# Rebalancing the decode-state matmuls over the PE tiles in `prep`, with a GpSimd evacuation path, and moving the chain's `Z` update to GpSimd

A Trainium2 kernel in Tile, reviewed for correctness before it was run.

## The reference

~~~python
import math
import jax, jax.numpy as jnp
from jax import lax
import numpy as np
D_MODEL = 2048
BATCH = 1
SEQ = 256
DEPTH = 1
DEC_BATCH = 8
DEC_SEQ = 1
PAST_LEN = 2048
PAGE_SIZE = 128
HEAD_DIM = 64
ATT_WIDTH = D_MODEL // 2
N_Q_HEADS = ATT_WIDTH // HEAD_DIM
N_KV_HEADS = 4
GQA_GROUP = N_Q_HEADS // N_KV_HEADS
KV_WIDTH = N_KV_HEADS * HEAD_DIM
RWKV_WIDTH = D_MODEL - ATT_WIDTH
RWKV_HEADS = RWKV_WIDTH // HEAD_DIM
WINDOW = 128
BLOCK = 128
N_BUCKETS = 32
MAX_DISTANCE = 128
DECAY_LORA = 64
AAA_LORA = 64
GATE_LORA = 128
D_FF = 5504
ATT_COLS = ATT_WIDTH + 2 * KV_WIDTH
SHIFT_COLS = 3 * RWKV_WIDTH + DECAY_LORA + AAA_LORA + GATE_LORA
IN_COLS = ATT_COLS + SHIFT_COLS
RMS_EPS = 1e-5
GN_EPS = 64e-5
FFN_RES = 0.5
kernel_name = "hymba_swa_sink_rwkv7_macaron_step"
def rmsnorm(x, g):
    xf = x.astype(jnp.float32)
    y = xf * lax.rsqrt(jnp.mean(xf * xf, axis=-1, keepdims=True) + RMS_EPS)
    return (y * g.astype(jnp.float32)).astype(x.dtype)
def swiglu(x, wg, wu, wd):
    return (jax.nn.silu(x @ wg) * (x @ wu)) @ wd
def t5_bucket(dist):
    n = jnp.maximum(dist, 0)
    max_exact = N_BUCKETS // 2
    nf = jnp.maximum(n, 1).astype(jnp.float32)
    large = max_exact + (jnp.log(nf / max_exact) / math.log(MAX_DISTANCE / max_exact)
                         * (N_BUCKETS - max_exact)).astype(jnp.int32)
    large = jnp.minimum(large, N_BUCKETS - 1)
    return jnp.where(n < max_exact, n, large)
def sink_attention(q, k, v, dist, valid, rel_bias, sinks):
    bias = rel_bias.astype(jnp.float32)[t5_bucket(dist)]
    bias = jnp.transpose(bias, (2, 0, 1)).reshape(N_KV_HEADS, GQA_GROUP, *dist.shape)
    s = jnp.einsum('...qhgd,...khd->...hgqk', q, k).astype(jnp.float32) * (HEAD_DIM ** -0.5) + bias
    s = jnp.where(valid[..., None, None, :, :], s, -jnp.inf)
    sink = sinks.astype(jnp.float32).reshape(N_KV_HEADS, GQA_GROUP)[:, :, None, None]
    m = jnp.maximum(jnp.max(s, axis=-1, keepdims=True), sink)
    p = jnp.exp(s - m)
    denom = jnp.sum(p, axis=-1, keepdims=True) + jnp.exp(sink - m)
    return jnp.einsum('...hgqk,...khd->...qhgd', (p / denom).astype(v.dtype), v)
def swa_prompt(q, k, v, rel_bias, sinks):
    B, S = q.shape[:2]
    nb = S // BLOCK
    qb = q.reshape(B, nb, BLOCK, N_KV_HEADS, GQA_GROUP, HEAD_DIM)
    pad = ((0, 0), (BLOCK, 0), (0, 0), (0, 0))
    kp = jnp.pad(k, pad).reshape(B, nb + 1, BLOCK, N_KV_HEADS, HEAD_DIM)
    vp = jnp.pad(v, pad).reshape(B, nb + 1, BLOCK, N_KV_HEADS, HEAD_DIM)
    kc = jnp.concatenate([kp[:, :-1], kp[:, 1:]], axis=2)
    vc = jnp.concatenate([vp[:, :-1], vp[:, 1:]], axis=2)
    qi = jnp.arange(BLOCK)[:, None]
    kj = jnp.arange(2 * BLOCK)[None, :]
    dist = BLOCK + qi - kj
    blk = jnp.arange(nb)[:, None, None]
    valid = (dist >= 0) & (dist <= WINDOW) & ((blk > 0) | (kj >= BLOCK))
    o = sink_attention(qb, kc, vc, dist, valid, rel_bias, sinks)
    L = min(WINDOW, S)
    return o.reshape(B, S, ATT_WIDTH), k[:, S - L:], v[:, S - L:]
def swa_decode(q, k, v, k_buf, v_buf, rel_bias, sinks):
    B, T = q.shape[:2]
    L = k_buf.shape[1]
    kc = jnp.concatenate([k_buf.astype(k.dtype), k], axis=1)
    vc = jnp.concatenate([v_buf.astype(v.dtype), v], axis=1)
    qi = jnp.arange(T)[:, None]
    kj = jnp.arange(L + T)[None, :]
    dist = L + qi - kj
    valid = (dist >= 0) & (dist <= WINDOW)
    o = sink_attention(q.reshape(B, T, N_KV_HEADS, GQA_GROUP, HEAD_DIM), kc, vc, dist, valid, rel_bias, sinks)
    return o.reshape(B, T, ATT_WIDTH), kc[:, -L:], vc[:, -L:]
def wkv_scan(S0, r, logw, k, v, kk, a):
    xs = tuple(jnp.swapaxes(t, 0, 1) for t in (r, logw, k, v, kk, a))
    def step(S, inp):
        r_t, lw_t, k_t, v_t, kk_t, a_t = inp
        sa = jnp.einsum('bhij,bhj->bhi', S, -kk_t)
        S = (S * jnp.exp(lw_t)[:, :, None, :] + sa[..., None] * (kk_t * a_t)[:, :, None, :]
             + v_t[..., None] * k_t[:, :, None, :])
        return S, jnp.einsum('bhij,bhj->bhi', S, r_t)
    S, ys = lax.scan(step, S0.astype(jnp.float32), xs)
    return S, jnp.swapaxes(ys, 0, 1)
def rwkv_time_mix(proj, shift0, wkv0, mu, w0, w2, a0, a2, g2, k_k, k_a, r_k, ln_w, ln_b):
    f32 = jnp.float32
    B, T = proj.shape[:2]
    prev = jnp.concatenate([shift0[:, None].astype(proj.dtype), proj[:, :-1]], axis=1)
    xm = (proj + mu * (prev - proj)).astype(f32)
    o1, o2, o3 = RWKV_WIDTH, 2 * RWKV_WIDTH, 3 * RWKV_WIDTH
    o4, o5 = o3 + DECAY_LORA, o3 + DECAY_LORA + AAA_LORA
    r, k, v = xm[..., :o1], xm[..., o1:o2], xm[..., o2:o3]
    wl, al, gl = xm[..., o3:o4], xm[..., o4:o5], xm[..., o5:]
    w = -jax.nn.softplus(-(w0.astype(f32) + jnp.tanh(wl) @ w2.astype(f32))) - 0.5
    logw = -jnp.exp(w)
    a = jax.nn.sigmoid(a0.astype(f32) + al @ a2.astype(f32))
    g = jax.nn.sigmoid(gl) @ g2.astype(f32)
    kk = k * k_k.astype(f32)
    k = k * (1.0 + (a - 1.0) * k_a.astype(f32))
    hs = lambda t: t.reshape(B, T, RWKV_HEADS, HEAD_DIM)
    r, logw, k, v, kk, a = hs(r), hs(logw), hs(k), hs(v), hs(kk), hs(a)
    kk = kk / jnp.maximum(jnp.sqrt(jnp.sum(kk * kk, axis=-1, keepdims=True)), 1e-12)
    S, y = wkv_scan(wkv0, r, logw, k, v, kk, a)
    mean = jnp.mean(y, axis=-1, keepdims=True)
    var = jnp.mean((y - mean) ** 2, axis=-1, keepdims=True)
    yn = ((y - mean) * lax.rsqrt(var + GN_EPS)).reshape(B, T, RWKV_WIDTH) * ln_w.astype(f32) + ln_b.astype(f32)
    bonus = jnp.sum(r * k * r_k.astype(f32), axis=-1, keepdims=True) * v
    out = (yn + bonus.reshape(B, T, RWKV_WIDTH)) * g
    return out, proj[:, -1], S
def trunk_layer(x, attend, shift0, wkv0, lp):
    (n1, f1g, f1u, f1d, nm, w_in, sinks, mu, w0, w2, a0, a2, g2,
     k_k, k_a, r_k, ln_w, ln_b, w_out, n2, f2g, f2u, f2d) = lp
    B, T = x.shape[:2]
    x = x + FFN_RES * swiglu(rmsnorm(x, n1), f1g, f1u, f1d)
    h = rmsnorm(x, nm)
    proj = h @ w_in
    q = proj[..., :ATT_WIDTH].reshape(B, T, N_Q_HEADS, HEAD_DIM)
    k = proj[..., ATT_WIDTH:ATT_WIDTH + KV_WIDTH].reshape(B, T, N_KV_HEADS, HEAD_DIM)
    v = proj[..., ATT_WIDTH + KV_WIDTH:ATT_COLS].reshape(B, T, N_KV_HEADS, HEAD_DIM)
    o_att, k_buf, v_buf = attend(q, k, v, sinks)
    o_rwkv, shift, S = rwkv_time_mix(proj[..., ATT_COLS:], shift0, wkv0, mu, w0, w2, a0, a2, g2,
                                     k_k, k_a, r_k, ln_w, ln_b)
    mixed = jnp.concatenate([o_att, o_rwkv.astype(o_att.dtype)], axis=-1)
    x = x + mixed @ w_out
    x = x + FFN_RES * swiglu(rmsnorm(x, n2), f2g, f2u, f2d)
    return x, k_buf, v_buf, S, shift
def setup_inputs(seed: int = 0) -> dict:
    key = jax.random.key(seed)
    ks = jax.random.split(key, 32)
    f32 = jnp.float32
    nrm = lambda k, shape, s: s * jax.random.normal(k, shape, f32)
    L_win = min(WINDOW, PAST_LEN)
    ramp = (jnp.arange(RWKV_WIDTH, dtype=f32) / (RWKV_WIDTH - 1)) ** 0.85
    return {
        "x_prompt": nrm(ks[0], (BATCH, SEQ, D_MODEL), 1.0),
        "x_sample": nrm(ks[1], (DEC_BATCH, DEC_SEQ, D_MODEL), 1.0),
        "cache_k": nrm(ks[2], (DEPTH, DEC_BATCH, L_win, N_KV_HEADS, HEAD_DIM), 1.0),
        "cache_v": nrm(ks[3], (DEPTH, DEC_BATCH, L_win, N_KV_HEADS, HEAD_DIM), 1.0),
        "state_wkv": nrm(ks[4], (DEPTH, DEC_BATCH, RWKV_HEADS, HEAD_DIM, HEAD_DIM), 0.5),
        "state_shift": nrm(ks[5], (DEPTH, DEC_BATCH, SHIFT_COLS), 1.0),
        "rel_bias": nrm(ks[6], (N_BUCKETS, N_Q_HEADS), 0.5),
        "ffn1_norm": 1.0 + nrm(ks[7], (DEPTH, D_MODEL), 0.02),
        "ffn1_w_gate": nrm(ks[8], (DEPTH, D_MODEL, D_FF), D_MODEL ** -0.5),
        "ffn1_w_up": nrm(ks[9], (DEPTH, D_MODEL, D_FF), D_MODEL ** -0.5),
        "ffn1_w_down": nrm(ks[10], (DEPTH, D_FF, D_MODEL), D_FF ** -0.5),
        "mix_norm": 1.0 + nrm(ks[11], (DEPTH, D_MODEL), 0.02),
        "w_in": nrm(ks[12], (DEPTH, D_MODEL, IN_COLS), D_MODEL ** -0.5),
        "attn_sinks": nrm(ks[13], (DEPTH, N_Q_HEADS), 0.5),
        "shift_mu": jax.random.uniform(ks[14], (DEPTH, SHIFT_COLS), f32),
        "decay_w0": -6.0 + 5.0 * ramp[None, :] + nrm(ks[15], (DEPTH, RWKV_WIDTH), 0.05),
        "decay_w2": nrm(ks[16], (DEPTH, DECAY_LORA, RWKV_WIDTH), 0.1 * DECAY_LORA ** -0.5),
        "aaa_a0": nrm(ks[17], (DEPTH, RWKV_WIDTH), 0.1),
        "aaa_a2": nrm(ks[18], (DEPTH, AAA_LORA, RWKV_WIDTH), AAA_LORA ** -0.5),
        "gate_g2": nrm(ks[19], (DEPTH, GATE_LORA, RWKV_WIDTH), GATE_LORA ** -0.5),
        "key_k": 0.85 + nrm(ks[20], (DEPTH, RWKV_WIDTH), 0.02),
        "key_a": 1.0 + nrm(ks[21], (DEPTH, RWKV_WIDTH), 0.02),
        "bonus_r_k": nrm(ks[22], (DEPTH, RWKV_HEADS, HEAD_DIM), 0.1),
        "ln_x_w": 1.0 + nrm(ks[23], (DEPTH, RWKV_WIDTH), 0.02),
        "ln_x_b": nrm(ks[24], (DEPTH, RWKV_WIDTH), 0.02),
        "w_out": nrm(ks[25], (DEPTH, D_MODEL, D_MODEL), D_MODEL ** -0.5),
        "ffn2_norm": 1.0 + nrm(ks[26], (DEPTH, D_MODEL), 0.02),
        "ffn2_w_gate": nrm(ks[27], (DEPTH, D_MODEL, D_FF), D_MODEL ** -0.5),
        "ffn2_w_up": nrm(ks[28], (DEPTH, D_MODEL, D_FF), D_MODEL ** -0.5),
        "ffn2_w_down": nrm(ks[29], (DEPTH, D_FF, D_MODEL), D_FF ** -0.5),
        "final_norm": 1.0 + nrm(ks[30], (D_MODEL,), 0.02),
    }
def reference(x_prompt, x_sample, cache_k, cache_v, state_wkv, state_shift, rel_bias,
              ffn1_norm, ffn1_w_gate, ffn1_w_up, ffn1_w_down, mix_norm, w_in, attn_sinks,
              shift_mu, decay_w0, decay_w2, aaa_a0, aaa_a2, gate_g2, key_k, key_a, bonus_r_k,
              ln_x_w, ln_x_b, w_out, ffn2_norm, ffn2_w_gate, ffn2_w_up, ffn2_w_down, final_norm):
    xp, xs = x_prompt, x_sample
    B = x_prompt.shape[0]
    kp_l, vp_l, sp_l, shp_l = [], [], [], []
    ks_l, vs_l, ss_l, shs_l = [], [], [], []
    for l in range(DEPTH):
        lp = (ffn1_norm[l], ffn1_w_gate[l], ffn1_w_up[l], ffn1_w_down[l], mix_norm[l], w_in[l],
              attn_sinks[l], shift_mu[l], decay_w0[l], decay_w2[l], aaa_a0[l], aaa_a2[l], gate_g2[l],
              key_k[l], key_a[l], bonus_r_k[l], ln_x_w[l], ln_x_b[l], w_out[l],
              ffn2_norm[l], ffn2_w_gate[l], ffn2_w_up[l], ffn2_w_down[l])
        shift0 = jnp.zeros((B, SHIFT_COLS), x_prompt.dtype)
        wkv0 = jnp.zeros((B, RWKV_HEADS, HEAD_DIM, HEAD_DIM), jnp.float32)
        xp, kp, vp, sp, shp = trunk_layer(
            xp, lambda q, k, v, s: swa_prompt(q, k, v, rel_bias, s), shift0, wkv0, lp)
        xs, kd, vd, sd, shd = trunk_layer(
            xs, lambda q, k, v, s, l=l: swa_decode(q, k, v, cache_k[l], cache_v[l], rel_bias, s),
            state_shift[l], state_wkv[l], lp)
        kp_l.append(kp); vp_l.append(vp); sp_l.append(sp); shp_l.append(shp)
        ks_l.append(kd); vs_l.append(vd); ss_l.append(sd); shs_l.append(shd)
    y_prompt = rmsnorm(xp, final_norm)
    y_sample = rmsnorm(xs, final_norm)
    new_k_prompt = jnp.stack(kp_l, 0)
    new_v_prompt = jnp.stack(vp_l, 0)
    new_wkv_prompt = jnp.stack(sp_l, 0)
    new_shift_prompt = jnp.stack(shp_l, 0)
    new_k_sample = jnp.stack(ks_l, 0)
    new_v_sample = jnp.stack(vs_l, 0)
    new_wkv_sample = jnp.stack(ss_l, 0)
    new_shift_sample = jnp.stack(shs_l, 0)
    return (y_prompt, y_sample, new_k_prompt, new_v_prompt, new_wkv_prompt, new_shift_prompt,
            new_k_sample, new_v_sample, new_wkv_sample, new_shift_sample)
_drawn_inputs = setup_inputs
def setup_inputs(seed=0):
    import zlib
    import numpy as np
    out = dict(_drawn_inputs(seed))
    spreads = {}
    factors = {'ffn1_norm': 4.411,
     'attn_sinks': 199.236,
     'decay_w2': 8.0,
     'key_k': 27.502,
     'ln_x_w': 39.762,
     'ln_x_b': 38.82,
     'ffn2_norm': 7.82,
     'final_norm': 20.67,
     'rel_bias': 24.164,
     'bonus_r_k': 3.372}
    for name, (base, spread) in spreads.items():
        noise = np.random.default_rng([zlib.crc32(name.encode()), seed]).standard_normal(out[name].shape)
        drawn = base * np.exp(spread * noise) if base else spread * noise
        out[name] = __import__('jax').numpy.asarray(drawn.astype(out[name].dtype))
    for name, factor in factors.items():
        out[name] = (out[name] * factor).astype(out[name].dtype)
    return out
~~~

## The kernel before

This version passed the check below.

Parts that the change does not touch are left out, as marked.

~~~python
import math
from contextlib import ExitStack, nullcontext
import numpy as np
import concourse.bass as bass
import concourse.tile as tile
from concourse import mybir
F32 = mybir.dt.float32
F32R = mybir.dt.float32r
AF = mybir.ActivationFunctionType
ALU = mybir.AluOpType
AX = mybir.AxisListType
P = 128
NP = 256
NB = 8
T = NP + NB
D = 2048
KD = 16
FF = 5504
NF = 43
NPAIR = 8
NSH = 26
NIN = 38
HALF = (slice(0, 64), slice(64, 128))
PARTS = [8, 7, 7, 7, 7, 7]
BATCH = [2, 2, 2, 2]
CH, NRAW, NHL = 4, 6, 4
NACC, NM = 3, 5
NH, NQ, NT, NLD = 16, 8, 16, 6
ROW = 320
NWARM = 11
NGM, NKR, NUV, NTT, NBT = 10, 5, 3, 2, 5
LAG = (8, 8, 5, 8)
P1 = (1, 3, 1, 1)
P2 = (2, 4, 1, 1)
TURN = 4
HOP = 3
NSTEP = 3
DWAIT = (11, 13, 13, 7)
PW = (2, 1, 3, 3, 9)
PZ = (2, 4, 2, 4)
PX = (1, 2, 1, 1)
DL = 2
XA = 3
ROWS = ((0, 96), (96, 96), (192, 72))
ALPHA = math.exp(-0.5)
LKV = 26
SEQ = [('b', 0), ('b', 1), ('b', 2), ('kv', 0), ('kv', 1), ('kv', 2), ('kv', 3), ('q', 0), ('q', 1), ('q', 2), ('q', 3), ('b', 3), ('q', 4), ('q', 5), ('q', 6), ('q', 7)]
PASS = [[0, 1, 2, 3], [8, 9, 10, 11, 12, 13, 14, 15], [4, 5, 6, 7]]
VG1, VGM, VG2, VGF = 0, 16, 32, 48
VMU, VKK, VKA, VA0, VRK, VLW, VLB, VSK, VSD = 64, 90, 98, 106, 114, 122, 130, 138, 154
NVEC = 155
CID, CBO, CCM, CMK = 0, 128, 256, 384
def body(tc, I, O):
    nc = tc.nc
    V, A, G, TE, SP = nc.vector, nc.scalar, nc.gpsimd, nc.tensor, nc.sync
# ... lines 56 to 60 left out
    def tt(e, out, a, b, op):
        return e.tensor_tensor(out=out, in0=a, in1=b, op=op)
    def stt(out, a, s, b, op0, op1):
        return V.scalar_tensor_tensor(out=out, in0=a, scalar=s, in1=b, op0=op0, op1=op1)
    def ts(e, out, a, s1, op0, s2=None, op1=None):
        k = {} if op1 is None else dict(op1=op1)
        e.tensor_scalar(out=out, in0=a, scalar1=s1, scalar2=s2, op0=op0, **k)
    def act(out, in_, f, **k):
        return A.activation(out=out, in_=in_, func=f, **k)
    def bc(ap, shape):
        return ap.broadcast_to(list(shape))
    def mm(out, lhsT, rhs, start=True, stop=True, **k):
        return TE.matmul(out, lhsT, rhs, start=start, stop=stop, **k)
    def behind(i):
        tc.add_manual_dep(i.ins, big[0].ins.name, mybir.DependencyInfo(mybir.DependencyClass.NoSync, mybir.DependencyReason.SCHED_ONLY))
# ... lines 76 to 90 left out
    with ExitStack() as ctx:
        cp = ctx.enter_context(tc.tile_pool(name="cp", bufs=1))
        sp = ctx.enter_context(tc.tile_pool(name="sp", bufs=1))
        wp = ctx.enter_context(tc.tile_pool(name="wp", bufs=1))
        pp = ctx.enter_context(tc.tile_pool(name="pp", bufs=1, space=bass.MemoryType.PSUM))
        dp = ctx.enter_context(tc.tile_pool(name="dp", bufs=1, space=bass.MemoryType.DRAM))
        cur = [None]
        def blk(tag, n, dt=F32):
            t = sp.tile([P, n * ROW + (16 if tag == "e" else 0)], dt, tag=tag, bufs=1, name=uid(tag))
# ... lines 100 to 102 left out
        def tmp(shape=(P, T), dt=F32):
            pool, n = cur[0]
            return pool.tile(list(shape), dt, tag="t", bufs=n, name=uid("t"))
        def acc():
            return pp.tile([P, 512], F32, tag="acc", bufs=NACC, name=uid("acc"))
        def mp():
            return pp.tile([P, 512], F32, tag="m", bufs=NM, name=uid("m"))
        def chunk(src, n, e, ahead=True):
            w = n * P
            with tc.high_priority() if ahead else nullcontext():
                raw = wp.tile([P, CH * P], F32, tag="raw", bufs=NRAW, name=uid("raw"))
                hi = wp.tile([P, CH * P], F32R, tag="hi", bufs=NHL, name=uid("hi"))
                lo = wp.tile([P, CH * P], F32R, tag="lo", bufs=NHL, name=uid("lo"))
# ... lines 116 to 134 left out
        vec = cp.tile([P, NVEC], F32, name="vec")
        C = cp.tile([P, 512], F32, name="C")
        ss = cp.tile([P, NSH, NB], F32, name="ss")
        ones = cp.tile([P, P], F32, name="ones")
        G.memset(ones, 1.0)
        eps = cp.tile([P, 3], F32, name="eps")
# ... lines 141 to 196 left out
        def hblock(nf):
            h = cur[0][0].tile([P, max(PARTS), 2, ROW], F32R, tag="h", bufs=2, name=uid("h"))
            return [(h[:, k, 1, :T], h[:, k, 0, :T]) for k in reversed(range(nf))]
        def ffn(nrm, xr, gu, dn, nxt, load, begin=None, side=None, ready=None, end=None):
            rstd = None
            f0 = 0
            for pi, nf in enumerate(PARTS):
# ... lines 204 to 228 left out
                for f in range(f0 + n0 if first else f0, f0 + nf):
                    pgu = [acc(), acc()]
                    if first and f == n0:
                        sq = iter(range(KD))
                        def step():
                            for k in [x for _, x in zip(range(2), sq)]:
                                nrm.square(xr[k], k % 2, True)
                    else:
                        step = None
                    if begin and pi and copies:
# ... lines 239 to 247 left out
                    now = [late.pop()]
                    for _ in range(len(late) if last else min(len(late), 2 if first and f == n0 + 1 else 1)):
                        now.append(late.pop(0))
                    for j, pg, pu in now:
                        E = V if last else G
# ... lines 253 to 259 left out
                        hi, lo = hs[j - f0]
                        A.copy(hi, u)
                        tt(E, lo, u, hi.bitcast(F32), ALU.subtract)
                if pi == len(PARTS) - 1:
                    nrm.xs = None
                for o in range(KD):
                    ps = acc()
                    gemm(ps, dn[o, :, f0 * P:(f0 + nf) * P], hs)
                    if end and pi == len(PARTS) - 1 and o == KD - 1:
                        end(ps, xr[o])
                        continue
                    stt(xr[o], ps[:, :T], 0.5, xr[o], ALU.mult, ALU.add)
                    if pi == len(PARTS) - 1:
                        nxt(o)
                f0 += nf
        def first_ffn(n2):
# ... lines 276 to 281 left out
            with tc.tile_pool(name="f1", bufs=1) as fp:
                cur[0] = (fp, NH)
                x0 = fp.tile([P, KD + T], F32, name="x0")
# ... lines 285 to 290 left out
                for e, j0, j1 in ((A, 1, 2), (SP, 2, 4)):
                    xg = fp.tile([P, j1 - j0, T], F32, name=uid("x"))
                    e.dma_start(xg, I["xT"][:, j0:j1, :])
                    xr += [xg[:, j] for j in range(j1 - j0)]
                def more(q):
                    xg = fp.tile([P, 4, T], F32, tag="x", bufs=3, name=uid("x"))
# ... lines 297 to 299 left out
        def dec_state(fp, XR):
# ... lines 301 to 303 left out
            def bj(i):
                return bc(XR[:, i:i + 1, :], shp)
            for k in range(64 // n):
                r = slice(k * n, k * n + n)
                S, t1, t2 = (fp.tile(list(shp), F32, tag="sd", bufs=9, name=uid("sd")) for _ in range(3))
                SP.dma_start(S, I["st"][:, r, :])
                yield
                keep(tt(V, t1, bc(XR[:, 3, r].unsqueeze(2), shp), bj(4), ALU.mult))
                keep(tt(V, S, S, bj(1), ALU.mult))
                keep(tt(V, t2, bc(XR[:, 0, r].unsqueeze(2), shp), bj(2), ALU.mult))
                keep(tt(V, S, S, t2, ALU.subtract))
                keep(tt(V, S, S, t1, ALU.add))
                yield
                SP.dma_start(O["wkvs"][:, r, :], S)
        def mixing(n2, n3, XD, XR):
            with tc.tile_pool(name="mx", bufs=1) as mx:
                cur[0] = (mx, NT)
                return mixing_body(mx, n2, n3, XD, XR)
        def mixing_body(mx, n2, n3, XD, XR):
            def fix(shape, name):
                return mx.tile(list(shape), F32, name=name)
            def ring(shape, tag, bufs):
                return mx.tile(list(shape), F32, tag=tag, bufs=bufs, name=uid(tag))
# ... lines 327 to 335 left out
            shc = fix((P, NSH, NB + 1), "shc")
            wc = fix((P, NPAIR, 4), "wc")
            tw = fix((65, T), "tw")
            G.memset(tw[64:65, :], 1.0)
            rs = fix((P, T), "rs")
            PJ = [fix((P, 268), f"pj{i}") for i in range(3)]
# ... lines 342 to 349 left out
            less = fix((P, 8), "less")
            ts(V, less, half[:, 0:8], -1.0, ALU.mult, 1.0, ALU.add)
            mu = vec[:, VMU:VMU + NSH]
            ts(V, nmu, mu, -1.0, ALU.mult, 1.0, ALU.add)
            tt(V, ss, ss, bc(mu.unsqueeze(2), (P, NSH, NB)), ALU.mult)
            qd = fix((P, 2, NB, 4), "qd")
            nbat = len(BATCH)
            scr = [dp.tile([BATCH[b] * 16, 1024], F32, tag=f"sa{b}", name=f"sa{b}") for b in range(nbat)]
# ... lines 358 to 366 left out
            def shifted(t, d):
# ... lines 368 to 372 left out
                act(d[:, :NP], pj[:, 0:NP], AF.Copy, scale=vc(VMU + t))
                A.copy(d[:, NP:], ss[:, t, :])
                stt(d, pj[:, 1:1 + T], nmu[:, t:t + 1], d, ALU.mult, ALU.add)
                return d
            la, sgl = fix((P, T), "la"), fix((P, T), "sgl")
# ... lines 378 to 381 left out
            def prep(p, bt, k, xrr, xk, xv):
# ... lines 383 to 388 left out
                act(sg, zp[:, :T], AF.Tanh, scale=0.5)
                ts(G, sg, sg, 0.5, ALU.mult, 0.5, ALU.add)
                act(a, ap[:, :T], AF.Tanh, scale=0.5, bias=half[:, 8 + p:9 + p])
                kk, b = tmp(), tmp()
# ... lines 393 to 396 left out
                mm(nps[:, :T], bo, b)
                A.copy(b, nps[:, :T])
                ts(G, b, b, 1e-24, ALU.max)
                tt(G, b, b, bc(eps[:, 2:3], (P, T)), ALU.pow)
                W, Wi = tmp((P, 4, 65)), tmp((P, 4, 64))
                V.tensor_tensor_scan(Wi.rearrange("p c t -> p (c t)"), keep, sg[:, :NP], 0.0, ALU.mult, ALU.add)
                G.memset(W[:, :, 0:1], 1.0)
                act(W[:, :, 1:65], Wi, AF.Exp, scale=-ALPHA)
                act(Wi, Wi, AF.Exp, scale=ALPHA)
                tc.keep_in_program_order(act(XD[:, 1, p, :], sg[:, NP:T], AF.Exp, scale=-ALPHA))
                G.tensor_copy(wc[:, p, :], W[:, :, 64])
                yield from pause(PW[1])
                rk = tmp((P, T + 2 * NB))
                tt(V, b, b, kk, ALU.mult)
                stt(b, a, 1.0, b, ALU.add, ALU.mult)
                act(a, a, AF.Identity, scale=half[:, p:p + 1], bias=less[:, p:p + 1])
                kx = a
                tt(V, kx, a, xk, ALU.mult)
                stt(rk[:, :T], xrr, vc(VRK + p), kx, ALU.mult, ALU.mult)
                yield
                BK, KR = ring((P, 4, 3, 64), "bk", 2), ring((P, 3, 4, 64), "kr", NKR)
                bt.KR[k] = KR
                stt(KR[:, 0], c4(kk), -0.5, W[:, :, 0:64], ALU.mult, ALU.mult)
                tt(V, KR[:, 1], c4(xrr), W[:, :, 1:65], ALU.mult)
                s4 = (P, 4, 2, 64)
                tt(V, BK[:, :, 0:3:2, :], bc(c4(b).unsqueeze(2), s4), bc(Wi.unsqueeze(2), s4), ALU.mult)
                tt(V, BK[:, :, 1, :], c4(kx), Wi, ALU.mult)
                ts(G, XD[:, 6, p, :], kk[:, NP:T], 0.5, ALU.mult)
                for i, src in ((2, b), (3, xv), (4, kx), (5, xrr)):
                    G.tensor_copy(XD[:, i, p, :], src[:, NP:T])
                dq = rk[:, T:].rearrange("p (s b) -> p s b", s=2)
                tt(G, XD[:, 7, p, :], XD[:, 1, p, :], XD[:, 5, p, :], ALU.mult)
                tt(G, dq, XD[:, 2:5:2, p, :], bc(XD[:, 5:6, p, :], (P, 2, NB)), ALU.mult)
                vp = mp()
                for tb in range(2):
                    TE.transpose(vp[:, tb * P:(tb + 1) * P], xv[:, tb * P:(tb + 1) * P], ident)
                for e in range(2):
                    for h in range(2):
                        A.copy(bt.UV[HALF[1 - h], e:4:2, k, HALF[h]],
                               vp[HALF[e], :256].rearrange("p (c t) -> p c t", c=2)[:, :, HALF[h]])
                yield from pause(PW[2])
                bps = mp()
                mm(bps[:, :T + 2 * NB], bo, rk)
                bv = rk[:, :T]
                bt.bv[k] = bv
                tt(V, bv, bps[:, :T], xv, ALU.mult)
                A.copy(rk[:, T:], bps[:, T:T + 2 * NB])
                bt.near += 1
                yield from pause(PX[0])
                while bt.near < bt.n:
                    yield
                gps = [mp(), mp()]
                for c in range(4):
                    for h in range(2):
                        r = HALF[h]
                        mm(gps[h][:, c * P:(c + 1) * P], BK[r, c, h:h + 2, :], KR[r, 0:2, c, :])
                for h in range(2):
                    gm = ring((P, 4, P), "gm", NGM)
                    bt.Gm[k][h] = gm
                    tt(V, gm, gps[h].rearrange("p (c t) -> p c t", c=4), bc(msk.unsqueeze(1), (P, 4, P)), ALU.mult)
                    for blk in range(2):
                        x = blk * 32
                        SP.dma_start(
                            scr[bt.i].rearrange("(h b k c) (s t) -> h b k s c t", h=2, b=2, c=4, s=32)[h, blk, k],
                            gm[h * 64 + x:h * 64 + x + 32, :, x:x + 32])
                    if h:
                        st = [load(I["sT"][p, :, 4 * i:4 * i + 4], (P, 4, 64)) for i in range(2)]
                    yield
                kp = mp()
                for tb in range(2):
                    TE.transpose(kp[:, tb * P:(tb + 1) * P], KR[:, 0, 2 * tb:2 * tb + 2, :], ident)
                for e in range(2):
                    for h in range(2):
                        A.copy(KR[HALF[h], 0, e:4:2, :],
                               kp[HALF[e], :256].rearrange("p (c t) -> p c t", c=2)[:, :, HALF[h]])
                bp = mp()
                for c in range(4):
                    TE.transpose(bp[:, c * P:(c + 1) * P], BK[:, c, 0:2, :], ident)
                bp = bp.rearrange("p (c t) -> p c t", c=4)
                BT = ring((P, 4, P), "BT", NBT)
                A.copy(BT[:, :, HALF[0]], bp[:, :, HALF[0]])
                for h in range(2):
                    A.copy(BT[HALF[h], :, HALF[1]], bp[HALF[1 - h], :, HALF[1]])
                bt.BT[k] = BT
                yield from pause(PX[1])
                gv, dps = mp(), mp()
                for i in range(NB):
                    c, g = i // 2, i % 2
                    for h in range(2):
                        r, o = HALF[h], HALF[1 - h]
                        mm(dps[r, 2 * i:2 * i + 2], st[i // 4][r, i % 4, :], XD[r, 6:8, p, i])
                        if h == g:
                            mm(gv[r, c * 64:c * 64 + 64], bt.Gm[k][h][o, c, 0:64], bt.UV[o, c, k, r])
                A.copy(KR[:, 2], gv[:, :256].rearrange("p (c t) -> p c t", c=4))
                dv = dps[:, 0:16].rearrange("p (b s) -> p s b", s=2)
                A.copy(XD[:, 0, p, :], dv[:, 0])
                tt(G, dq, dq, XD[:, 0:4:3, p, :], ALU.mult)
                tt(V, dq[:, 0], dv[:, 1], dq[:, 0], ALU.subtract)
                tt(G, XD[:, 7, p, :], dq[:, 0], dq[:, 1], ALU.add)
                yield
                bt.left -= 1
            def newbatch(i):
                bt = Batch()
                n = BATCH[i]
                bt.i, bt.n, bt.left, bt.p0, bt.near = i, n, n, sum(BATCH[:i]), 0
                bt.KR, bt.bv = [None] * n, [None] * n
                bt.Gm = [[None, None] for _ in range(n)]
                bt.BT = [None] * n
                bt.UV = ring((P, 4, n, P), "uv", NUV)
                return bt
            def chain(bt):
                n = bt.n
                while bt.left:
                    yield
                nr = n * 16
                ng = P // nr
                nj = 32 // ng
                X = ring((ng * nr, 32, 32), "X", 1)
                Y = ring((ng * nr, nj, 32), "Xt", 1)
                SP.dma_start(X.rearrange("p s t -> p (s t)"), bc(scr[bt.i].unsqueeze(1), (nr, ng, 1024)))
                for g in range(ng):
                    SP.dma_start(Y.rearrange("(r g) j t -> g r j t", g=ng)[g],
                                 scr[bt.i].rearrange("r (j g t) -> g r j t", g=ng, t=32)[g])
                TT = ring((P, n * 4, 64), "TT", NTT)
                for h in range(2):
                    G.memset(TT[h * 64 + 32:h * 64 + 64, :, 0:32], 0.0)
                yield from pause(DWAIT[bt.i])
                for s in range(1, 31):
                    m, w = -(-s // ng), 31 - s
                    t = ring((ng * nr, m, w), "st", 2)
                    shp = (ng * nr, m, w)
                    keep = behind if s == 1 else lambda i: i
                    keep(tt(V, t, bc(X[:, s:s + 1, s + 1:], shp), bc(Y[:, :m, s:s + 1], shp), ALU.mult))
                    tt(V, Y[:, :m, s + 1:], Y[:, :m, s + 1:], t, ALU.add)
                    if s % NSTEP == 0:
                        yield
                YT = X[:, 0:nj, :]
                V.transpose(YT, Y)
                W, PT = ring((P, n, 3, 64), "W", 1), ring((P, n, 3, 64), "PT", 1)
                TN = PT.rearrange("p k c t -> p (k c t)")[:, :n * 128].rearrange("p (m t) -> p m t", t=32)
                tt(V, TN.rearrange("p m (j g) -> p m j g", g=ng), YT.rearrange("p j (m g) -> p m j g", g=ng),
                   bc(unit.rearrange("p (j g) -> p j g", g=ng).unsqueeze(1), (P, n * 4, nj, ng)), ALU.add)
                V.transpose(TT[:, :, 32:64], TN)
                for h in range(2):
# ... lines 541 to 551 left out
                for h in range(2):
                    r = slice(h * 64 + 32, h * 64 + 64)
                    A.copy(zs[r], ps[r, :n * P].rearrange("p (c t) -> p c t", t=32))
                yield from pause(PZ[bt.i])
                ps = mp()
# ... lines 557 to 560 left out
                for h in range(2):
                    r = slice(h * 64, h * 64 + 32)
                    A.copy(TT[r, :, 32:64], ps[r, :n * P].rearrange("p (c t) -> p c t", t=32))
                yield from pause(P1[bt.i])
                uv = bt.UV
                N = ring((P, n, 4, 64), "N", 1)
                ub, wb = mp(), mp()
                for k in range(n):
                    for c in range(4):
                        x = (k * 4 + c) * 64
                        for h in range(2):
                            r, o = HALF[h], HALF[1 - h]
                            mm(ub[o, x:x + 64], TT[r, k * 4 + c, :], bt.KR[k][r, 2, c, :])
                            if c:
                                mm(wb[r, x:x + 64], TT[r, k * 4 + c, :], bt.KR[k][r, 0, c, :])
                v = wb[:, :n * 256].rearrange("p (k c t) -> p k c t", k=n, c=4)
                A.copy(W, v[:, :, 1:4, :])
                v = ub[:, :n * 256].rearrange("p (k c t) -> p c k t", k=n, c=4)
                for h in range(2):
                    (A.copy, V.tensor_copy)[h](uv[HALF[h], :, :, HALF[h]], v[HALF[1 - h]])
                yield from pause(P2[bt.i])
                pb, gb = mp(), mp()
                for k in range(n):
                    for c in range(1, 4):
                        x = (k * 3 + c - 1) * 64
                        for h in range(2):
                            r, o = HALF[h], HALF[1 - h]
                            mm(pb[o, x:x + 64], W[r, k, c - 1, :], bt.BT[k][r, c, r])
                            mm(gb[r, x:x + 64], W[r, k, c - 1, :], bt.Gm[k][h][r, c, 64:128])
                v = pb[:, :n * 192].rearrange("p (k c t) -> p k c t", k=n, c=3)
                for h in range(2):
                    A.copy(PT[HALF[h]], v[HALF[1 - h]])
                v = gb[:, :n * 192].rearrange("p (k c t) -> p k c t", k=n, c=3)
                for k in range(n):
                    tt(V, bt.KR[k][:, 1, 1:4, :], v[:, k], bt.KR[k][:, 1, 1:4, :], ALU.add)
                pN, pY = mp(), mp()
                for k in range(n):
                    for c in range(4):
                        x = (k * 4 + c) * 64
                        for h in range(2):
                            r = HALF[h]
                            mm(pN[r, x:x + 64], bt.BT[k][:, c, r], uv[:, c, k, r])
                for k in range(n):
                    for c in range(4):
                        x = (k * 4 + c) * 64
                        for h in range(2):
                            mm(pY[HALF[1 - h], x:x + 64], bt.Gm[k][h][:, c, 64:128], uv[:, c, k, HALF[h]],
                               k + c == 0, c == 0, skip_group_check=True)
                tt(V, N, pN[:, :n * 256].rearrange("p (k c t) -> p k c t", k=n, c=4),
                   bc(wc[:, bt.p0:bt.p0 + n, :].unsqueeze(3), (P, n, 4, 64)), ALU.mult)
                yield from pause(PX[3])
                S = N[:, :, 0, :]
                for c in range(1, 4):
                    ps = mp()
                    for k in range(n):
                        x = (k * 4 + c) * 64
                        for h in range(2):
                            r, o = HALF[h], HALF[1 - h]
                            mm(ps[r, k * 64:k * 64 + 64], PT[r, k, c - 1, :], S[r, k])
                            mm(pY[o, x:x + 64], bt.KR[k][r, 1, c, :], S[r, k], False, True, skip_group_check=True)
                    Z, Sn = ring((P, n, 64), "Z", 2), ring((P, n, 64), "S", 3)
                    for k in range(n):
                        stt(Z[:, k], S[:, k], wc[:, bt.p0 + k, c:c + 1], N[:, k, c, :], ALU.mult, ALU.add)
                    for k in range(n):
                        stt(Sn[:, k], ps[:, k * 64:k * 64 + 64], wc[:, bt.p0 + k, c:c + 1], Z[:, k], ALU.mult, ALU.add)
                    S = Sn
                    yield from pause(PX[2])
                for k in range(n):
                    A.dma_start(O["wkvp"][bt.p0 + k], S[:, k])
                g2s = [load(I["g2"][bt.p0 + k], (P, P)) for k in range(n)]
                yield from gnorm(bt, pY, N, g2s)
                if len(bts) == nbat and bt is bts[-1]:
                    spawn(turned())
                yield
            def turned():
                yield from pause(TURN)
                ps, xt = mp(), mp()
                for i in range(5):
                    TE.transpose((ps, xt)[i > 3][0:64, i % 4 * P:i % 4 * P + P], XD[:, i, :, :], ident)
                yield
                for h in range(2):
                    A.copy(XR[HALF[h], 0:4], ps[0:64].rearrange("p (c t) -> p c t", c=4)[:, :, HALF[h]])
                    A.copy(XR[HALF[h], 4], xt[0:64, HALF[h]])
                yield
            def gnorm(bt, pY, N, g2s):
                n = bt.n
                n4, nd = 4 * n, n * NB
                y, yc = (x.rearrange("p (s t) -> p s t", t=64) for x in (pY[:, :n * NP], N.rearrange("p k c t -> p (k c t)")))
                yd = XD[:, 7, bt.p0:bt.p0 + n, :].rearrange("p k b -> p (k b)")
                r = ring((P, n4 + nd), "yr", 1)
                m = r[:, :n4]
                V.tensor_reduce(out=m, in_=y, op=ALU.add, axis=AX.X)
                stt(yc, bc(m.unsqueeze(2), (P, n4, 64)), -1.0 / 64, y, ALU.mult, ALU.add)
                dps = mp()
                mm(dps[:, :nd], cm, yd)
                sq = ring((P, n * NP + nd), "ysq", 1)
                act(sq[:, n * NP:], dps[:, :nd], AF.Square)
                act(sq[:, :n * NP], yc.rearrange("p s t -> p (s t)"), AF.Square)
                yield from pause(PW[3])
                mm(dps[:, nd:2 * nd], bo, sq[:, n * NP:])
                act(r[:, n4:], dps[:, nd:2 * nd], AF.Sqrt, scale=1.0 / 64, bias=eps[:, 1:2])
                V.tensor_reduce(out=m, in_=sq[:, :n * NP].rearrange("p (s t) -> p s t", t=64), op=ALU.add, axis=AX.X)
                act(m, m, AF.Sqrt, scale=1.0 / 64, bias=eps[:, 1:2])
                V.reciprocal(r, r)
                tt(V, yc, yc, bc(m.unsqueeze(2), (P, n4, 64)), ALU.mult)
                tt(V, sq[:, :nd], dps[:, :nd], r[:, n4:], ALU.mult)
                yield from pause(HOP)
                tp = mp()
# ... lines 669 to 671 left out
                for k in range(n):
                    p, o = bt.p0 + k, yb[bt.p0 + k]
                    gp = mp()
                    mm(gp[:, :T], g2s[k], sgl)
                    o4, b4 = (x[:, :NP].rearrange("p (q e t) -> p q e t", q=2, e=2) for x in (o, bt.bv[k]))
                    t4 = tp[:, k * NP:(k + 1) * NP].rearrange("p (q g t) -> p q g t", q=2, g=2)
                    for e in range(2):
                        for h in range(2):
                            r = HALF[h]
                            stt(o4[r, :, e, :], t4[HALF[e], :, 1 - h, :], vc(VLW + p)[r], b4[r, :, e, :], ALU.mult, ALU.add)
                    stt(o[:, NP:], sq[:, k * NB:(k + 1) * NB], vc(VLW + p), bt.bv[k][:, NP:], ALU.mult, ALU.add)
                    stt(o, o, vc(VLB + p), gp[:, :T], ALU.add, ALU.mult)
                    mixed[p] = o
            kT, Vt = [None] * 2, [None] * 2
            dkv = fix((P, 2, 2, NB), "dkv")
            kvn = [None] * 2
            def kvtask(w, p, xs):
                for h in range(2):
                    r = HALF[h]
                    A.dma_start(O[("kp", "vp")[w]][p, r], xs[h % len(xs)][r, P:NP])
                    G.tensor_copy(dkv[r, w, p, :], xs[h % len(xs)][r, NP:T])
# ... lines 693 to 696 left out
                if w:
                    for tb in range(2):
                        TE.transpose(tp[:, tb * P:(tb + 1) * P], x[:, tb * P:(tb + 1) * P], ident)
                    Vt[p] = kvb[4 + p][:, :256].rearrange("p (c t) -> p c t", c=2)
                    A.copy(Vt[p], tp[:, :256].rearrange("p (c t) -> p c t", c=2))
                if p == 0:
                    kvn[w] = tmp((8, 256))
                A.copy(kvn[w][:, p * P:(p + 1) * P], tp[0:8, 256:384])
                if p:
                    A.dma_start(O[("ks", "vs")[w]][:, 127, :], kvn[w])
            def softmax(s, mxv, sinks, n):
                nm, sm, es = (ring((P, 4), "st" + x, 6) for x in "abc")
                ts(V, nm[:, :n], mxv[:, :n], -1.0, ALU.mult)
                for j in range(n):
                    act(s[j], s[j], AF.Exp, bias=nm[:, j:j + 1], accum_out=sm[:, j:j + 1])
                w = n // len(sinks)
                for h, x in enumerate(sinks):
                    act(es[:, h * w:(h + 1) * w], nm[:, h * w:(h + 1) * w], AF.Exp, bias=x)
                tt(V, sm[:, :n], sm[:, :n], es[:, :n], ALU.add)
                V.reciprocal(sm[:, :n], sm[:, :n])
                for j in range(n):
                    if j < 2:
                        ts(V, s[j], s[j], sm[:, j:j + 1], ALU.mult)
                    else:
                        act(s[j], s[j], AF.Copy, scale=sm[:, j:j + 1])
            def attend(t, q):
# ... lines 723 to 728 left out
                for a, b, n in ((0, P, NP), (NP, 0, P)):
                    for h in (1, 0):
                        r = HALF[h]
                        hold(mm(spp[h][:, a:a + n], q[r, b:b + P], kT[p][r, 0:n]))
                        hold = tc.keep_in_program_order
                sc = [(tmp((P, 256)), tmp((P, P))) for h in range(2)]
                mxv = ring((P, 4), "mxv", 6)
                for h, sps in enumerate(spp):
                    s1, s0 = sc[h]
                    head = (2 * p + h) * 4 + t % 4
                    for s, a, b, j in ((s1, sps[:, 0:256], bs[h], 0), (s0, sps[:, 256:384], bs[h][:, P:256], 1)):
                        V.tensor_tensor_reduce(out=s, in0=a, in1=b, op0=ALU.add, op1=ALU.max, scale=1.0,
                                               scalar=vc(VSK + head), accum_out=mxv[:, 2 * h + j:2 * h + j + 1])
                softmax([x for y in sc for x in y], mxv, [vc(VSK + (2 * p + h) * 4 + t % 4) for h in range(2)], 4)
                yield
                yield from pause(PW[4])
                for s1, s0 in sc:
# ... lines 746 to 748 left out
                    TE.transpose(tp[:, 2 * P:3 * P], s1[:, P:256], ident)
                    A.copy(s1, tp[:, 0:256])
                    V.tensor_copy(s0, tp[:, 256:384])
                yield
# ... lines 753 to 755 left out
                for i, a in ((0, 0), (1, P)):
                    for h in (1, 0):
                        r = HALF[h]
                        hold(mm(op[r, a:NP], Vt[p][:, i, r], pt[h][i], i == 0, i == 1))
                        hold = tc.keep_in_program_order
                A.copy(q[:, :NP], op[:, :NP])
                mixed[8 + t] = q
            sd = fix((P, P), "sd")
            odv = [None]
            qbs = [fix((P, NB, 2, 4), f"qb{p}") for p in range(2)]
            def dec_scores(p):
# ... lines 767 to 769 left out
                for h in range(2):
                    r = HALF[h]
                    G.tensor_copy(qb[r, :, h, :], qd[r, p])
                for b in range(0, NB, 4):
# ... lines 774 to 778 left out
                    for j in range(4):
                        x = (b + j) * 4
                        for r in HALF:
                            mm(sv[r, :, x:x + 4], kcs[j // 2][:, j % 2, r], qb[:, b + j])
                A.copy(sd.rearrange("p (h x) -> p h x", h=2)[:, :, p * 32:p * 32 + 32], sv)
            def dec_attend(att, scores):
                while any(g in tasks for g in scores):
                    yield
                st = sd
                pr = qbs[0].rearrange("p b h i -> p (b h i)").rearrange("p (a b i) -> p a b i", a=2, i=4)
                for p in range(2):
                    tt(G, pr[:, p], qd[:, p], bc(dkv[:, 0, p, :].unsqueeze(2), (P, NB, 4)), ALU.mult)
                yield
                s2 = mp()
                TE.transpose(s2[:, 0:P], st, ident)
                for h in range(2):
                    r = HALF[h]
                    mm(s2[r, P:P + 1], pr[r], ones[r, 0:1])
                bd = load(I["bd"], (P, 129))
                s = tmp((P, 129))
                mxv = ring((P, 4), "mxv", 6)
                V.tensor_tensor_reduce(out=s, in0=s2[:, 0:129], in1=bd, op0=ALU.add, op1=ALU.max, scale=1.0,
                                       scalar=vc(VSD), accum_out=mxv[:, 0:1])
                softmax([s], mxv, [vc(VSD)], 1)
# ... lines 803 to 807 left out
                pt = sd
                A.copy(pt, tp[:, 0:P])
                pn = mp()
                mm(pn[:, 0:P], ones, dg)
                od = qbs[1].rearrange("p b h i -> p (b h i)").rearrange("p (a b i) -> p a b i", a=2, i=4)
                for p in range(2):
                    for h in range(2):
                        r = HALF[h]
                        x = h * 64 + p * 32
                        tt(V, od[r, p], pn[r, x:x + 32].rearrange("p (b i) -> p b i", i=4),
                           bc(dkv[r, 1, p, :].unsqueeze(2), (64, NB, 4)), ALU.mult)
                yield
                op = mp()
# ... lines 821 to 823 left out
                for b in range(NB):
                    for p in range(2):
                        c0 = p * 32 + b * 4
                        for h in range(2):
                            mm(ov[HALF[h], h, c0:c0 + 4], cvs[0][:, p * P:(p + 1) * P][:, HALF[h]], pv[:, h, c0:c0 + 4])
                    cvs.pop(0)
                    if b + 2 < NB:
# ... lines 831 to 834 left out
                for h in range(2):
                    r = HALF[h]
                    tt(V, of[r], ov[r, h, :], of[r], ALU.add)
                odv[0] = od
            shifted(0, la)
            act(tw[0:64, :], la[0:64, :], AF.Tanh)
            shifted(1, sgl)
            act(sgl, sgl, AF.Tanh, scale=0.5)
            ts(G, sgl, sgl, 0.5, ALU.mult, 0.5, ALU.add)
            bat, att, bts, scores = [], [], [], []
            for kind, i in SEQ:
                if kind == "b":
                    bt = newbatch(i)
                    for k in range(BATCH[i]):
                        p = bt.p0 + k
                        x = [shifted(2 + 3 * p + j, tmp()) for j in range(3)]
                        spawn(prep(p, bt, k, *x))
# ... lines 852 to 855 left out
                elif kind == "kv":
                    w, p = i // 2, i % 2
                    ps = win(LKV + i)
                    if w:
                        xs = (tmp(),)
                        with tc.high_priority():
                            tt(V, xs[0], ps[:, :T], rs, ALU.mult)
                    else:
                        xs = (kvb[p],)
                        kT[p] = xs[0]
                        with tc.high_priority():
                            tt(V, xs[0], ps[:, :T], rs, ALU.mult)
                    spawn(kvtask(w, p, xs))
                else:
                    ps = win(LKV + 4 + i)
                    q = ob[i]
# ... lines 872 to 925 left out
        def second_ffn(n3, xr, XR):
# ... lines 927 to 930 left out
            with tc.tile_pool(name="f2", bufs=1) as fp:
                cur[0] = (fp, NH)
                ys = [fp.tile([P, 4, T], F32, tag="y", bufs=4, name=uid("y")) for _ in range(4)]
                rt = fp.tile([P, 48], F32, name="rt")
                sq = fp.tile([P, NQ, T], F32, name="sq")
# ... lines 936 to 977 left out
                yt = fp.tile([P, 3, 512], F32, name="yt")
# ... lines 979 to 999 left out
        xsp = [dp.tile([P, T], F32, tag=f"xsp{o}", name=f"xsp{o}") for o in range(KD)]
# ... lines 1001 to 1004 left out
        with tc.tile_pool(name="dx", bufs=1) as dx:
            XD = dx.tile([P, 8, NPAIR, NB], F32, name="XD")
            XR = dx.tile([P, 5, 64], F32, name="XR")
            second_ffn(n3, mixing(n2, n3, XD, XR), XR)
OUTS = dict(yT=(P, 12, T), yt=(T, 512), kp=(2, P, P), vp=(2, P, P), ks=(NB, P, 256), vs=(NB, P, 256),
# ... lines 1010 to 1083 left out
def kernel(**inputs):
# ... lines 1085 to 1088 left out
    I = {k: nc.dram_tensor("in_" + k, v.shape, mybir.dt.from_np(v.dtype), kind="ExternalInput").ap()
         for k, v in arrays.items()}
    O = {k: nc.dram_tensor("out_" + k, s, F32, kind="ExternalOutput").ap() for k, s in OUTS.items()}
# ... lines 1092 to 1096 left out
~~~

## The change

The eight per-sample state products and four `gv` products of each head pair are spread evenly over the four 64×64 tiles of the PE array, six per tile instead of eight and four. To do so, samples 6 and 7 write their products to the opposite partition half of `dps`. One ScalarE copy evacuates all sixteen columns into the spent `st[0]` tile, and GpSimd places them in `XD`, swapping the halves back for those two samples. In the chain, `Z = S*wc + N` moves from per-pair VectorE instructions to two GpSimd instructions per step.

~~~diff
--- before.py
+++ after.py
@@ -479,20 +479,27 @@
                     A.copy(BT[HALF[h], :, HALF[1]], bp[HALF[1 - h], :, HALF[1]])
                 bt.BT[k] = BT
                 yield from pause(PX[1])
                 gv, dps = mp(), mp()
-                for i in range(NB):
-                    c, g = i // 2, i % 2
+                for c in range(6):
+                    for h in range(2):
+                        mm(dps[HALF[h], 2 * c:2 * c + 2], st[c // 4][HALF[h], c % 4, :], XD[HALF[h], 6:8, p, c])
                     for h in range(2):
                         r, o = HALF[h], HALF[1 - h]
-                        mm(dps[r, 2 * i:2 * i + 2], st[i // 4][r, i % 4, :], XD[r, 6:8, p, i])
-                        if h == g:
+                        if c < 4:
                             mm(gv[r, c * 64:c * 64 + 64], bt.Gm[k][h][o, c, 0:64], bt.UV[o, c, k, r])
+                        else:
+                            i = c + 2
+                            mm(dps[o, 2 * i:2 * i + 2], st[1][r, i % 4, :], XD[r, 6:8, p, i])
                 A.copy(KR[:, 2], gv[:, :256].rearrange("p (c t) -> p c t", c=4))
-                dv = dps[:, 0:16].rearrange("p (b s) -> p s b", s=2)
-                A.copy(XD[:, 0, p, :], dv[:, 0])
+                both = st[0][:, 0, 0:16]
+                A.copy(both, dps[:, 0:16])
+                dv = both.rearrange("p (b s) -> p s b", s=2)
+                G.tensor_copy(XD[:, 0:8:7, p, 0:6], dv[:, :, 0:6])
+                for h in range(2):
+                    G.tensor_copy(XD[HALF[h], 0:8:7, p, 6:8], dv[HALF[1 - h], :, 6:8])
                 tt(G, dq, dq, XD[:, 0:4:3, p, :], ALU.mult)
-                tt(V, dq[:, 0], dv[:, 1], dq[:, 0], ALU.subtract)
+                tt(G, dq[:, 0], XD[:, 7, p, :], dq[:, 0], ALU.subtract)
                 tt(G, XD[:, 7, p, :], dq[:, 0], dq[:, 1], ALU.add)
                 yield
                 bt.left -= 1
             def newbatch(i):
@@ -618,10 +625,10 @@
                             r, o = HALF[h], HALF[1 - h]
                             mm(ps[r, k * 64:k * 64 + 64], PT[r, k, c - 1, :], S[r, k])
                             mm(pY[o, x:x + 64], bt.KR[k][r, 1, c, :], S[r, k], False, True, skip_group_check=True)
                     Z, Sn = ring((P, n, 64), "Z", 2), ring((P, n, 64), "S", 3)
-                    for k in range(n):
-                        stt(Z[:, k], S[:, k], wc[:, bt.p0 + k, c:c + 1], N[:, k, c, :], ALU.mult, ALU.add)
+                    tt(G, Z, S, bc(wc[:, bt.p0:bt.p0 + n, c:c + 1], (P, n, 64)), ALU.mult)
+                    tt(G, Z, Z, N[:, :, c, :], ALU.add)
                     for k in range(n):
                         stt(Sn[:, k], ps[:, k * 64:k * 64 + 64], wc[:, bt.p0 + k, c:c + 1], Z[:, k], ALU.mult, ALU.add)
                     S = Sn
                     yield from pause(PX[2])
~~~

## The check

The check is the build for the chip, then a run in the instruction-level simulator with its race detector on. The run must end, and the outputs must be finite and agree with the reference within bounds. The ways it can end:

A. it passes
B. a data race: two accesses to the same memory (SBUF, PSUM or DRAM) that nothing orders, a PSUM bank conflict among them
C. a semaphore race: a wait that different increments can meet, or an increment or clear that is not ordered with a wait and can change what the wait sees
D. deadlock or hang: instructions wait on each other for ever, whether the build finds the cycle, the simulator stops, or the run times out
E. NaN or inf turns up in an output or on the way
F. wrong values: finite, but they differ from the reference by more than the check allows
G. a read of memory that was never written or still holds another tile's data, or an access out of bounds
H. the build refuses the kernel: no space, an operand or instruction that the hardware rules do not allow, or a check of the builder such as low-precision accumulation
I. the chip stops the program with an error

## The review, before the run

**Coverage and indices.** The first inner loop covers samples 0..5 with `st[c // 4][HALF[h], c % 4, :]`. The `else` branch sets `i = c + 2`, which gives 6 and 7, with `st[1]` rows 2 and 3. All eight samples are computed once per head. The `gv` products for c = 0..3 and both halves are the same set as before.

**Half swap.** Samples 6 and 7 of head h land in `dps[HALF[1-h], 12:16]`. The copy `XD[HALF[h], 0:8:7, p, 6:8]` reads `dv[HALF[1 - h], :, 6:8]`, which undoes the swap. `0:8:7` selects planes 0 and 7, matching s = 0 and 1. Safe.

**Arithmetic.** Plane 7 held w·r, the matmuls' second column. It is overwritten with the product only after `A.copy(both, ...)`, which follows every matmul. Then `dq[:,0] = XD[:,7] - dq[:,0]` equals the old `dv[:,1] - dq[:,0]`, and the final add rewrites plane 7. Same values.

**Scratch reuse.** `both = st[0][:, 0, 0:16]` overwrites weights that sample 0's matmuls read. Tile records the WAR, and the copy also waits for all of `dps`. The slot is held a little longer among `NLD = 6`, but nothing is allocated between the write and its last read. No new slot cycle is visible.

**GpSimd.** Its operands are all SBUF, since `both`, `XD`, `dq`, `S`, `wc`, `N` and `Z` are. The half-crossing `G.tensor_copy` is new in the visible code. GpSimd cores are not ordered with each other by program order, so the next `tt(G, dq, ...)` needs a completion wait, which Tile generates. A builder refusal of the 64-partition shift is possible but unsupported by anything shown.

**Chain.** `wc[:, p0:p0+n, c:c+1]` broadcasts to (P, n, 64). Both `S = N[:, :, 0, :]` and `Sn` have that shape. Multiply then add matches the old `stt`. `Z` still has two slots, and its reader on VectorE is tracked.

**PSUM written-bits.** Every `dps` and `gv` matmul starts and stops its own group on disjoint columns. Clearing another column's bits loses no data. Safe.

**PSUM bank by row tile: the doubtful place.** Before, `dps[r]` was written only from input rows r, and `gv[r]` only from rows o. Each bank half therefore had one row tile. The other visible 64-row pairs keep this too, among them `ub[o]` against `wb[r]`, `pb[o]` against `gb[r]`, `pY[o]` against `ps[r]`, and one `gps[h]` bank per h.

The new order for c = 4, as (row, column), is (0,0), (1,1), (0,1), (1,0), all into bank `dps`. The second and third write partitions 64..127 from rows 64..127 and then from rows 0..63, back to back. The fourth does the same on partitions 0..63, and the (0,0) matmul of c = 5 follows it at once.

The Trainium skill's PSUM page says different row tiles must not access one bank at the same time and that software must order them. It reports a collision error at four or more columns and silently wrong sums at one or two; these matmuls have two. Disjoint columns do not help, because the conflict is by bank and quadrant.

No quoted line orders them. Both matmuls run on `TE`, and the skill's TensorE page says matmuls in different tiles overlap with starts about 4 ns apart. Tile's bank tracking may treat two PE writes as ordered by their queue. The free columns `gv[:, 256:]` would have kept one row tile per half, since `gv[o]` is already fed from rows r.

Least trust: `mm(dps[o, 2 * i:2 * i + 2], st[1][r, i % 4, :], XD[r, 6:8, p, i])`. The forecast turns on whether the check sees conflicts between two PE row tiles, or whether Tile orders them.

A 0.41, B 0.43, C 0.01, D 0.03, E 0.01, F 0.04, G 0.02, H 0.04, I 0.01

Forecast: B

## The result

The version failed with a data race.

~~~text
PsumBankConflict: PSUM bank conflict (core 0): PE WRITE(m2158_11525) and the earlier PE WRITE(m2158_11525) both use PSUM bank 2, partitions 64-95, and nothing orders them: the earlier instruction is PE instruction #6940 and engine PE is only synchronized with PE instructions through #6908. PSUM collision: two Tensor Engine matmuls from different row tiles (stationary operands at SBUF partitions 64 and 0, tiling mode 64x64) write the same PSUM bank quadrant (partitions 64-127 and 64-127) without ordering. The PE array runs different row tiles of one tiling mode concurrently; on trn2 this is NRT error 1004 (PSUM_COLLISION) at 4 or more fp32 columns per matmul and silently wrong sums at 1-2 columns. Order the two with a semaphore wait, or put them on different banks. (neuron-cc's scheduler fences such pairs, in a pass concourse does not run; Tile serializes the accesses to each PSUM bank.)
Prior Instruction I-11543 :  PE Matmult out=[dt.float32@m2158_11525_set+32776:[[512, 64], [1, 2]]] in=[dt.float32@XD_10394_set+33156:[[512, 64], [64, 2]], dt.float32@ld2136_11421_set+16384:[[256, 64], [1, 64]]] start_tensor_calc=True stop_tensor_calc=True tile_size=(64, 64) tile_position=(64, 64) 
Current Instruction I-11544 :  PE Matmult out=[dt.float32@m2158_11525_set+32780:[[512, 64], [1, 2]]] in=[dt.float32@XD_10394_set+390:[[512, 64], [64, 2]], dt.float32@ld2136_11421_set+128:[[256, 64], [1, 64]]] start_tensor_calc=True stop_tensor_calc=True tile_size=(64, 64) tile_position=(0, 64) 
~~~

## The repair

A later version passed the same check. Against the failing version:

~~~diff
--- before.py
+++ after.py
@@ -483,22 +483,23 @@
                 for c in range(6):
                     for h in range(2):
                         mm(dps[HALF[h], 2 * c:2 * c + 2], st[c // 4][HALF[h], c % 4, :], XD[HALF[h], 6:8, p, c])
                     for h in range(2):
                         r, o = HALF[h], HALF[1 - h]
                         if c < 4:
                             mm(gv[r, c * 64:c * 64 + 64], bt.Gm[k][h][o, c, 0:64], bt.UV[o, c, k, r])
                         else:
                             i = c + 2
-                            mm(dps[o, 2 * i:2 * i + 2], st[1][r, i % 4, :], XD[r, 6:8, p, i])
+                            mm(gv[o, 244 + 2 * i:246 + 2 * i], st[1][r, i % 4, :], XD[r, 6:8, p, i])
                 A.copy(KR[:, 2], gv[:, :256].rearrange("p (c t) -> p c t", c=4))
                 both = st[0][:, 0, 0:16]
-                A.copy(both, dps[:, 0:16])
+                A.copy(both[:, 0:12], dps[:, 0:12])
+                A.copy(both[:, 12:16], gv[:, 256:260])
                 dv = both.rearrange("p (b s) -> p s b", s=2)
                 G.tensor_copy(XD[:, 0:8:7, p, 0:6], dv[:, :, 0:6])
                 for h in range(2):
                     G.tensor_copy(XD[HALF[h], 0:8:7, p, 6:8], dv[HALF[1 - h], :, 6:8])
                 tt(G, dq, dq, XD[:, 0:4:3, p, :], ALU.mult)
                 tt(G, dq[:, 0], XD[:, 7, p, :], dq[:, 0], ALU.subtract)
                 tt(G, XD[:, 7, p, :], dq[:, 0], dq[:, 1], ALU.add)
                 yield
                 bt.left -= 1
~~~

## Why

The fault is the `else` branch of the new loop:

`mm(dps[o, 2 * i:2 * i + 2], st[1][r, i % 4, :], XD[r, 6:8, p, i])`

It writes `dps` half `o` with operands from partition half `r`. The same trip has already written that half from its own rows: `mm(dps[HALF[h], 2 * c:2 * c + 2], st[c // 4][HALF[h], c % 4, :], XD[HALF[h], 6:8, p, c])`. A 64-row operand's start partition selects the row tile, and the output's start partition selects the column tile. Each half of bank `dps` is therefore fed by two row tiles.

The addresses in the message identify the trip:

- **Output.** The tile has 512 columns per partition, so offset 32768 is partition 64, column 0. The earlier write at 32776 is column 8, which is `2 * c` for c = 4, h = 1. The current write at 32780 is column 12, which is `2 * i` for i = 6, reached at c = 4, h = 0.
- **Moving operand.** `XD` has 8·8·8 = 512 elements per partition. 33156 − 32768 = 388 = 6·64 + 0·8 + 4, so it is plane 6, p = 0, sample 4, on the upper half. 390 is plane 6, p = 0, sample 6, on the lower half.
- **Stationary operand.** With 256 elements per partition, 16384 is partition 64, row 0 of `st[1]`. 128 is partition 0, row 2, which is `i % 4` for i = 6.

The pair is thus the last matmul of the first inner loop and the first of the second inner loop, at c = 4 for pair p = 0. Their tile positions are (64, 64) and (0, 64), and the instruction names I-11543 and I-11544 are consecutive. PE is only synchronized with its own work through #6908, while the earlier write is #6940. Different columns do not separate them, because the conflict is by bank and quadrant.

Trips c < 4 are clean. There `dps` half `r` is fed only by rows `r`, and `gv` half `r` only by rows `o`. The version before kept the same rule for all eight samples.

The repair writes samples 6 and 7 to `gv[o, 244 + 2 * i:246 + 2 * i]`, which is columns 256:258 and 258:260. `gv` half `o` is already fed from rows `r`, so each half of both banks has one row tile again. This is a cure: matmuls of different row tiles no longer share a bank quadrant here, so these matmuls need no ordering against each other on that account. The four-tile balance is kept.

The two copies `A.copy(both[:, 0:12], dps[:, 0:12])` and `A.copy(both[:, 12:16], gv[:, 256:260])` follow from the move. They gather the same sixteen columns into `both` and do not themselves remove the conflict. The copy into `KR[:, 2]` still reads only `gv[:, :256]`.

The half-crossing `G.tensor_copy`, the GpSimd subtraction and the `Z` update on GpSimd have nothing to do with the fault. The passing version keeps them unchanged.

By the same reading, the h = 1 write of that branch and both writes at c = 5 break the same rule; the message names one pair, and the others were not seen in a run. The message also says "Tile serializes the accesses to each PSUM bank", yet these two writes were left unordered. The evidence does not say why Tile added no wait, nor whether the values in the simulator were wrong.

## On a chip

It would probably do harm: the Trainium skill's page "PSUM — Partial Sum Buffer" reports that unordered writes from two row tiles of one tiling mode into one bank and quadrant give silently wrong sums at one or two fp32 columns, and error 1004 at four or more. These matmuls write two columns each, so wrong values with no error are the likely form. No chip run of this kernel is shown.

## The review in hindsight

The review was right, on the right line and for the right reason. The deciding step was to list the tiles at c = 4 as "(0,0), (1,1), (0,1), (1,0), all into bank `dps`". It then noted that the second and third write partitions 64..127 from two different row halves, "back to back". Those are the two instructions that the tool names.

It also compared the loop with the old code and the other visible 64-row matmuls, where each bank half had one row tile. It pointed to "the free columns `gv[:, 256:]`", which is where the repair put the two samples.

What it left open was whether the check sees conflicts between two PE row tiles, and whether Tile orders them: "Tile's bank tracking may treat two PE writes as ordered by their queue". So it gave A almost the same chance as B. The run shows that the check sees such a conflict and found no ordering between the two writes. The points it closed as safe, the half swap, the GpSimd operands and the `Z` shapes, stand unchanged in the version that passed.

## What to carry to other kernels

When matmuls smaller than the array are moved to other PE tiles, write down for each PSUM bank and quadrant which row tile feeds it, taken from the operands' start partition. Two row tiles of one tiling mode must not write one bank quadrant without ordering, and disjoint columns do not help. Issue order on the one PE queue is not ordering for this purpose, and use of Tile did not supply a wait here. The repair here kept the balance over all four tiles by giving each row tile its own bank for a given half.
